# A change to a kernel

A Trainium2 kernel in raw Bass. Each change is traced through the code before it is run; then its result is given, and at the end why.

## The inputs

From the reference program:

~~~python
D_MODEL = 1024
BATCH = 1
SEQ = 512
DEPTH = 1
D_MIX = D_MODEL
GLA_HEADS = 4
GLA_DV = D_MIX // 2 // GLA_HEADS
GLA_DK = GLA_DV // 2
GLA_LOWRANK = 16
GLA_TAU = 16.0
GLA_CHUNK = 64
SWA_HEADS = 8
SWA_KV_HEADS = 2
SWA_HD = (D_MIX - GLA_HEADS * GLA_DV) // SWA_HEADS
SWA_WINDOW = 128
D_FF = 2816
CONV_K = 3
EPS = 1e-6
GLA_Q = GLA_HEADS * GLA_DK
GLA_K = GLA_HEADS * GLA_DK
GLA_V = GLA_HEADS * GLA_DV
GLA_R = GLA_HEADS * GLA_DV
SWA_Q = SWA_HEADS * SWA_HD
SWA_K = SWA_KV_HEADS * SWA_HD
SWA_V = SWA_KV_HEADS * SWA_HD
SPLITS = (GLA_Q, GLA_K, GLA_V, GLA_R, GLA_LOWRANK, SWA_Q, SWA_K, SWA_V)
P_IN = sum(SPLITS)
DEPTH_2 = 2
N_MIXERS = 3
HEAD_DIM = 64
BLOCK = 128
D_FF_2 = 4 * D_MODEL
A_HEADS = D_MODEL // HEAD_DIM
A_GROUPS = ((128, 1, 6), (512, 4, 5), (2048, 16, 5))
B_HEADS = D_MODEL // (2 * HEAD_DIM)
C_HEADS = D_MODEL // HEAD_DIM
C_KV_HEADS = 4
C_GROUP = C_HEADS // C_KV_HEADS
GRID_W = 64
ROPE_THETA = 10000.0
AXIS_ROPE_DIM = HEAD_DIM // 2
def setup_inputs(seed=0):
    out = dict(first_inputs(seed))
    for name, value in second_inputs(seed + 1).items():
        if name != "x":
            out[name + "_2"] = value
    return out
def setup_inputs(seed=0):
    import zlib
    import numpy as np
    out = dict(_drawn_inputs(seed))
    spreads = {}
    factors = {'mix_norm': 3.506,
     'b_alpha': 3.941,
     'gla_norm': 7.061,
     'q_norm': 8.0,
     'k_norm': 8.0,
     'sinks': 17.351,
     'ffn_norm': 4.826,
     'conv_b': 4.433,
     'norm_mix_g_2': 5.208,
     'norm_final_g_2': 8.303,
     'b_lambda_2': 4.96,
     'b_subln_g_2': 64.0,
     'norm_mlp_g_2': 8.0}
    for name, (base, spread) in spreads.items():
        noise = np.random.default_rng([zlib.crc32(name.encode()), seed]).standard_normal(out[name].shape)
        drawn = base * np.exp(spread * noise) if base else spread * noise
        out[name] = __import__('jax').numpy.asarray(drawn.astype(out[name].dtype))
    for name, factor in factors.items():
        out[name] = (out[name] * factor).astype(out[name].dtype)
    return out
~~~

## The kernel

This version passes the check below. Parts that the changes do not touch are left out, as marked.

~~~python
import math
from contextlib import ExitStack
import numpy as np
import concourse.bass as bass
from concourse import mybir
F32 = mybir.dt.float32
F32R = mybir.dt.float32r
ALU = mybir.AluOpType
ACT = mybir.ActivationFunctionType
P = 128
S = 512
D = 1024
KD = D // P
# ... lines 14 to 29 left out
OUT_DVE = 6
# ... lines 31 to 142 left out
def program(nc, x_in, params, consts, buckets, swa_table, weights, pairs, tables, out):
    with ExitStack() as ctx:
        def sb(name, shape, dt=F32):
            return ctx.enter_context(nc.sbuf_tensor(name, shape, dt))
        def sem(name):
            return ctx.enter_context(nc.semaphore(name))
# ... lines 149 to 158 left out
        with nc.sbuf_tensor("y", [P, 2, KD, HS], F32) as y:
            pass
        with nc.sbuf_tensor("xn_raw", [P, 2 * KD, S], F32) as xn_raw:
            pass
        xn_hi = sb("xn_hi", [P, KD, S], F32R)
        xn_lo = sb("xn_lo", [P, KD, S], F32R)
        stage = sb("stage", [P, 2, KD, P])
        w_hi = sb("w_hi", [P, 2, KD, P], F32R)
        w_lo = sb("w_lo", [P, 2, KD, P], F32R)
        with nc.sbuf_tensor("ff_space", [P, 2 * KD, S], F32) as early_space:
            with nc.sbuf_tensor("z", [P, N_IN, S], F32) as z, nc.sbuf_tensor("qkv", [P, 2, 3, S], F32) as qkv, \
                    nc.sbuf_tensor("prob", [P, 2, 2, S], F32) as prob, \
                    nc.sbuf_tensor("v_tok", [P, 2, 2, NQ, P], F32) as v_tok:
                pass
        with nc.sbuf_tensor("arena_raw", [P, 2 * NF1, S], F32) as arena_raw:
            pass
        arena = sb("arena", [P, 2 * NF1, S], F32R)
        v_split = sb("v_split", [P, 2, 2, NQ, P], F32R)
        with nc.sbuf_tensor("bias_slots", [P, 7, S], F32R) as bias_slots:
            pass
        bias = sb("bias", [P, 2, 2, EXT])
        tmp = sb("tmp", [P, 4, S])
        rstd = sb("rstd", [P, S])
        with nc.sbuf_tensor("rstd_slot", [P, S], F32R) as rstd_slot:
            pass
        rstd_h = sb("rstd_h", [P, S])
        con = sb("con", [P, N_CON])
        sm = sb("sm", [P, 2, 8])
        rc = sb("rc", [P, 2, 8])
        es = sb("es", [P, 2, 8])
        lhe = sb("lhe", [P, 2, NQ, 6])
        par = sb("par", [P, N_PAR])
        mean_r = sb("mean_r", [P, P], F32R)
# ... lines 192 to 197 stand in the diff
        up_slots += [v_split[:, a, b].rearrange("p t f -> p (t f)") for a in range(2) for b in range(2)]
        up_slots += [xn_hi[:, 0], xn_hi[:, 1]]
        up_hi = {k: up_slots[2 * i] for i, k in enumerate(SLOT_ORDER)}
        up_lo = {k: up_slots[2 * i + 1] for i, k in enumerate(SLOT_ORDER)}
        def up_raw(q, r):
            if q % 2:
                return stage[:, r].rearrange("p k c -> p (k c)")
            blocks = xn_raw[:, KD + 2 * r:KD + 2 * r + 2] if q else arena_raw[:, 12 + 2 * r:14 + 2 * r]
            return blocks.rearrange("p k s -> p (k s)")
        def up_s3(q):
            return xn_raw[:, 3 - q % 2] if q else arena_raw[:, 10]
        def up_s4(q):
            return xn_raw[:, 4] if q else arena_raw[:, 11]
        p1_copy, u2_copy, u3_copy = rstd[:, 0:HS], rstd[:, HS:S], xn_raw[:, 7, 0:HS]
        f1 = [arena_raw[:, f] for f in range(N_IN_ARENA)] + [xn_raw[:, k] for k in (12, 13, 14, 15, 5, 6)]
        f1_hi = [(w_hi, w_lo)[f // 2 % 2][:, f // 4].rearrange("p (a k) c -> p a (k c)", a=2)[:, f % 2] for f in range(N_EARLY)]
        f1_hi += [bias_slots[:, f - N_EARLY] for f in range(N_EARLY, NF_PLAIN - 1)]
        f1_hi.append(rstd_slot[:])
        f1_lo = [arena[:, f] for f in range(N_EARLY)] + [xn_hi[:, k] for k in (0, 1, 2, 3, 4, 7)] + [xn_lo[:, k] for k in range(2)]
        def down_home(j):
            if j < KD:
                a = N_IN_ARENA + 4 * F_FREE[j % 2]
                return arena[:, a:a + 2], arena[:, a + 2:a + 4]
            if j == KD:
                return arena[:, 20:22], arena[:, 22:24]
            return [v_split[:, a].rearrange("p b t f -> p b (t f)") for a in range(2)]
        def down_hi(t):
            j = t - T_DOWN1
            return w_hi[:, t % 2] if j >= KD + 2 else down_home(j)[0].rearrange("p a (c f) -> p (a c) f", f=P)
        def down_lo(t):
            j = t - T_DOWN1
            return w_lo[:, t % 2] if j >= KD + 2 else down_home(j)[1].rearrange("p a (c f) -> p (a c) f", f=P)
# ... lines 230 to 241 left out
        quad_in = [[prob[:, r].rearrange("p h s -> p (h s)") for r in range(2)],
                   [stage[:, r].rearrange("p k c -> p (k c)") for r in range(2)]]
# ... lines 244 to 247 left out
        FC_LO = 24
        fc_hi = arena[:, 0:14].rearrange("p k s -> p (k s)").rearrange("p (i c s) -> p i c s", i=4, c=7)
        fc_lo = arena[:, FC_LO:FC_LO + 14].rearrange("p k s -> p (k s)").rearrange("p (i c s) -> p i c s", i=4, c=7)
        flat_tmp = tmp[:].rearrange("p a s -> p (a s)")
        outer_sums = flat_tmp[:, 5 * HS:8 * HS].rearrange("p (c s) -> p c s", c=3)[:, 0:3:2]
        oT = z[:, 0:KD, :]
        pT = z[:, KD:2 * KD, :].rearrange("p (h k) s -> p h k s", h=2)
        banks = [ctx.enter_context(nc.psum_tensor(f"bank{i}", [P, S], F32)) for i in range(8)]
        G = banks[0:2]
        SC = banks[2:4]
        TR = banks[4:6]
        OB = banks[6]
        MB = banks[7]
        END_MEAN = (MB, OB)
        R1, R2, R5 = SC, TR[0][:, 0:HS], MB[:, 0:HS]
        SUM_X, SUM_Y = TR[1], OB
        ROOT, T12, B12 = MB, OB, TR[0][:, 0:HS]
        def up_bank(i, p_):
            if i < N_PLAIN:
                return banks[2 * ((N_PLAIN - 1 - i) % 2) + p_]
            return (G, (SUM_X, SUM_Y))[i == NF1 - 1][p_]
        def pcol(name, a=0, b=None):
            s, e = _cols[name]
            return par[:, s + a:(e if b is None else s + b)]
        def ccol(name):
            s, e = _ccols[name]
            return con[:, s:e]
        ident = ccol("ident")
        par_in = sem("par_in")
        con_in, buckets_in = sem("con_in"), sem("buckets_in")
# ... lines 278 to 283 stand in the diff
        tile_done = sem("tile_done")
        evac = [sem(f"evac{i}") for i in range(2)]
        x_in_done = [sem(f"x_in{i}") for i in range(len(X_PARTS))]
        const_ready, acc_zero = sem("const_ready"), sem("acc_zero")
        sq_ready, acc_done, ss_done = sem("sq_ready"), sem("acc_done"), sem("ss_done")
        rstd_ready = sem("rstd_ready")
        glr_made = sem("glr_made")
        glr_done, glr_parts, gate_in = sem("glr_done"), sem("glr_parts"), sem("gate_in")
        gate_abs, gate_log = sem("gate_abs"), sem("gate_log")
        decay_sum, decay_exp, decay_diff, key_exp = sem("decay_sum"), sem("decay_exp"), sem("decay_diff"), sem("key_exp")
        gla_keys = sem("gla_keys")
        turned_in, turned_out = sem("turned_in"), sem("turned_out")
        state_in, state_out = sem("state_in"), sem("state_out")
        gla_a, gla_masked, gla_o, gla_sq, gla_ss = sem("gla_a"), sem("gla_masked"), sem("gla_o"), sem("gla_sq"), sem("gla_ss")
        gla_r, swn_r, post_r = sem("gla_r"), sem("swn_r"), sem("post_r")
        gla_t, gla_hi, gla_lo = sem("gla_t"), sem("gla_hi"), sem("gla_lo")
        gla_last_lo = sem("gla_last_lo")
        gla_queries, gla_x_ready = sem("gla_queries"), sem("gla_x_ready")
        swn_sq, swn_ss, swn_done = sem("swn_sq"), sem("swn_ss"), sem("swn_done")
        swn_hi, swn_lo = sem("swn_hi"), sem("swn_lo")
        gv_sum, gv_steps, gv_ready = sem("gv_sum"), sem("gv_steps"), sem("gv_ready")
        sig_done, gla_ln = sem("sig_done"), sem("gla_ln")
        swa_hi, swa_lo = sem("swa_hi"), sem("swa_lo")
        conv_0, conv_1, conv_2, silu_done, f_made = sem("conv_0"), sem("conv_1"), sem("conv_2"), sem("silu_done"), sem("f_made")
        ffh_ready, ff_ready = sem("ffh_ready"), sem("ff_ready")
        up_moved = sem("up_moved")
        factor_made, factor_low = sem("factor_made"), sem("factor_low")
        out_half = sem("out_half")
        tab_mm, tab_sb, tables_saved = sem("tab_mm"), sem("tab_sb"), sem("tables_saved")
        lam_steps = sem("lam_steps")
# ... lines 314 to 319 left out
        scaled_out, final_ready, final_pool = sem("scaled_out"), sem("final_ready"), sem("final_pool")
# ... lines 321 to 329 left out
        out_sent = sem("out_sent")
# ... lines 331 to 334 left out
        def link(key, eng, ins):
            at[key] += 1
            ins.then_inc(chains[key], 1)
# ... lines 338 to 409 left out
        def _(sp):
            def load(m, p_, first=False):
                if not first:
                    sp.wait_ge(lo_ready, 2 * m + p_ - 1)
                if isinstance(m, int):
                    src = weights[2 * m + p_]
                else:
                    src = weights[bass.ds(2 * m + p_, 1)].rearrange("o p c -> (o p) c")
                sp.dma_start(stage[:, p_].rearrange("p k c -> p (k c)"), src).then_inc(stage_full[p_], 16)
            def loads(t0, t1):
                with sp.Fori(t0 // 2, t1 // 2) as m:
                    for p_ in range(2):
                        load(m, p_)
            def quad_load(q, r):
                if q >= 2:
                    sp.wait_ge(slot_low, UP_LOWS + 5 * (q - 2) + (LO_POOL[HI_S4] if r == 0 else LO_POOL[HI_A22]))
                sp.dma_start(quad_in[q % 2][r], pairs[2 * (Q_UP + q) + r]).then_inc(quad_full[q % 2], 16)
            def mlp2_loads(l):
                for n in range(N_CH):
                    t = T_MLP2[l] + KD * n
                    q = quad_at(l, n)
                    if n:
                        for r in range(2):
                            quad_load(q, r)
                        sp.wait_ge(slot_low, UP_LOWS + 5 * q)
                        loads(t, t + 2)
                    loads(t + 2, t + 4)
                    if n == 0:
                        sp.wait_ge(xn_ready, KD * (4 + 2 * l))
                        for r in range(2):
                            quad_load(q, r)
                    loads(t + 4, t + 8)
                    for r in range(2):
                        sp.wait_ge(lo_ready, t + KD - 1 + r)
                        quad_load(q + 1, r)
                    for j in range(2, QUADS):
                        for r in range(2):
                            quad_load(q + j, r)
                if l == 0:
                    sp.wait_ge(slot_low, UP_LOWS + 5 * quad_at(1, 0))
            def bias_load(core, table, p, q_, used):
                if used is not None:
                    sp.wait_ge(core.maxed, used)
                if core is swa:
                    sp.dma_start(swa_bias[:, q_], table[p]).then_inc(bias_in[q_], 16)
                elif core is dil and not near(p):
                    sp.dma_start(bias[:, q_, :, 3 * P:4 * P], toeplitz(tables[2], p)).then_inc(bias_in[q_], 16)
                else:
                    sp.dma_start(bias[:, q_], toeplitz(table, p)).then_inc(bias_in[q_], 16)
            def x_load(i):
                a, b = X_PARTS[i]
                sp.dma_start(x_space[:, X_AT + a * S:X_AT + b * S], x_in[:, X_AT + a * S:X_AT + b * S]).then_inc(x_in_done[i], 16)
            def first_slab():
                sp.dma_start(stage[:, 0, 0:4].rearrange("p k c -> p (k c)"), weights[0][:, 0:4 * P]).then_inc(first_half, 16)
            first_slab()
            x_load(1)
            x_load(2)
            sp.dma_start(stage[:, 1].rearrange("p k c -> p (k c)"), weights[1]).then_inc(stage_full[1], 16)
            x_load(3)
# ... lines 469 to 476 stand in the diff
            bias_load(swa, swa_table, 2, 0, 8)
            loads(12, 16)
            bias_load(swa, swa_table, 3, 1, 16)
            loads(16, T_MLP1)
            sp.wait_ge(swa.maxed, 8 * 4)
            sp.wait_ge(gla_o, 2)
            sp.dma_start(flat_bias[:, 2 * S:4 * S], buckets).then_inc(buckets_in, 16)
            loads(T_MLP1, T_MLP1 + 4)
            sp.wait_ge(tab_sb, 2)
            for l in range(2):
                for b in range(2):
                    sp.dma_start(tables[l][:, b * S:(b + 1) * S], table_sb[l][32 * b:32 * b + 16]).then_inc(tables_saved, 16)
            sp.dma_start(tables[2], table_sb[0][64:80, 0:256]).then_inc(tables_saved, 16)
            def up_load(q):
                if q == 1:
                    sp.wait_ge(lo_ready, T_DOWN1)
                elif q >= 2:
                    sp.wait_ge(slot_low, UP_LOW_AT[HI_A22, q - 2])
                if q == 2:
                    sp.wait_ge(tile_done, T_DOWN1)
                for r in range(2):
                    sp.dma_start(up_raw(q, r), pairs[2 * q + r]).then_inc(quad_full[q % 2], 16)
            loads(T_MLP1 + 4, T_MLP1 + 8)
            up_load(0)
            loads(T_MLP1 + 8, T_DOWN1)
            for q in range(1, Q_UP):
                up_load(q)
            sp.wait_ge(slot_low, UP_LOW_AT[HI_A22, Q_UP - 1 - (Q_UP % 2)])
            loads(T_DOWN1, T_DOWN1 + KD + 4)
            sp.wait_ge(tile_done, T_DOWN1 + KD)
            for r in range(2):
                quad_load(0, r)
            loads(T_DOWN1 + KD + 4, T_QKV[0])
            for r in range(2):
                sp.wait_ge(lo_ready, T_QKV[0] - 1 + r)
                quad_load(1, r)
            for j in range(2, QUADS):
                for r in range(2):
                    quad_load(j, r)
            sp.wait_ge(tables_saved, 80)
            sp.wait_ge(tile_done, T_QKV[0])
            for p in range(2):
                bias_load(dil, tables[0], p, p, None)
            sp.wait_ge(slot_low, UP_LOWS + 5 * QUADS)
            for l, core in enumerate((dil, dif)):
                T = T_QKV[l]
                loads(T, T + 2)
                if l == 1:
                    sp.wait_ge(dil.maxed, 8 * PAIRS)
                    for p in range(2):
                        bias_load(core, tables[l], p, p, None)
                loads(T + 2, T + 8)
                for p in range(1, PAIRS - 1):
                    bias_load(core, tables[l], p + 1, (p + 1) % 2, 8 * p)
                    a = 3 * p + 5 if l == 1 or p <= NEAR else 2 * p + 8
                    for t in range(T + a, T + a + (3 if l == 1 or p < NEAR else 2)):
                        load(t // 2, t % 2)
                if l == 0:
                    loads(T + 2 * PAIRS + 6, T_MLP2[0] + 2)
# ... lines 536 to 545 stand in the diff
            def split_lo(m, p_):
                pool.wait_ge(hi_ready, 2 * m + p_ + 1)
# ... lines 548 to 554 stand in the diff
                for k in (4 * half, 4 * half + 2):
                    ins = nc.gpsimd.tensor_tensor(w_lo[:, t, k:k + 2], stage[:, t, k:k + 2],
                                                  w_hi[:, t, k:k + 2].bitcast(F32), ALU.subtract)
                if half:
                    ins.then_inc(lo_ready, 1)
            def gla_low(i):
                pool.wait_ge(gla_hi, i + 1)
                nc.gpsimd.tensor_tensor(ff_lo[:, HEAD_AT[i]], gla_x[i], ff_hi[:, HEAD_AT[i]].bitcast(F32),
                                        ALU.subtract).then_inc(gla_lo, 1)
            def swn_low(i):
                pool.wait_ge(swn_hi, i + 1)
                if i:
                    pool.wait_ge(swn_ss, i)
                nc.gpsimd.tensor_tensor(swn_split[:, 1], tmp[:, i % 2], swn_split[:, 0].bitcast(F32),
                                        ALU.subtract).then_inc(swn_lo, 1)
            for t in range(2, T_OUT + 3):
                if t == 7:
                    swn_low(1)
                split_lo(t // 2, t % 2)
                if t - 1 in SUMS_AT and t != 7:
                    swn_low(SUMS_AT.index(t - 1))
            gla_low(0)
            gla_low(1)
            split_lo(T_OUT // 2 + 1, 1)
            split_lo(T_OUT // 2 + 2, 0)
            split_lo(T_OUT // 2 + 2, 1)
            def split_los(t0, t1):
                with pool.Fori(t0 // 2, t1 // 2) as m:
                    for p_ in range(2):
                        split_lo(m, p_)
# ... lines 585 to 640 left out
            def up_low(k, q):
                a1, a2 = up_raw(q, 0), up_raw(q, 1)
                raw = {HI_A11: a1[:, 0:S], HI_A12: a1[:, S:], HI_A22: a2[:, S:], HI_S3: up_s3(q), HI_S4: up_s4(q)}[k]
                pool.wait_ge(slot_high, UP_HIGH_AT[k, q])
                nc.gpsimd.tensor_tensor(up_lo[k], raw, up_hi[k].bitcast(F32), ALU.subtract).then_inc(slot_low, 1)
# ... lines 646 to 649 left out
            def down_low(t):
                for k in range(0, KD if t >= T_DOWN1 + KD else N_EARLY, KD // 4):
                    ks = slice(k, k + KD // 4)
                    ins = nc.gpsimd.tensor_tensor(down_lo(t)[:, ks], stage[:, t % 2, ks], down_hi(t)[:, ks].bitcast(F32), ALU.subtract)
                ins.then_inc(lo_ready, 1)
            def down_split_lo(t):
                pool.wait_ge(hi_ready, t + 1)
# ... lines 657 to 735 left out
            for h in range(2):
# ... lines 737 to 739 left out
                for k in range(OUT_DVE, KD):
                    yk = y[:, 1 - h, k]
                    nc.gpsimd.tensor_tensor(yk, yk, rstd[:, cols], ALU.mult).then_inc(final_pool, 1)
        @block.tensor
        def _(pe):
            skip = [0]
            def tile(m, p_, hi, lo, nk=KD, ready=None, late=None, inside=None, at=3):
                pe.wait_ge(hi_ready, 2 * m + p_ + 1)
                if not (isinstance(m, int) and m == 0):
# ... lines 749 to 752 left out
                def highs(ks, first):
                    for k in ks:
# ... lines 755 to 758 left out
                        pe.matmul(G[p_][:], w_hi[:, p_, k], hi[:, k], start=(first and k == ks[0]), stop=False)
                        mm = pe.matmul(G[p_][:], w_hi[:, p_, k], lo[:, k], start=False, stop=False)
                    return mm
                def lows(ks, last):
                    for k in ks:
                        mm = pe.matmul(G[p_][:], w_lo[:, p_, k], hi[:, k], start=False, stop=(last and k == ks[-1]))
                    return mm
                if inside is not None:
# ... lines 767 to 769 left out
                    pe.wait_ge(lo_ready, 2 * m + p_ + 1)
                    lows(ks, True).then_inc(tile_done, 1)
                elif ready is None and late is None:
                    highs(ks, True).then_inc(hi_free, 1)
                    pe.wait_ge(lo_ready, 2 * m + p_ + 1)
                    lows(ks, True).then_inc(tile_done, 1)
                else:
                    highs(ks[:-1], True)
                    pe.wait_ge(lo_ready, 2 * m + p_ + 1)
# ... lines 779 to 781 left out
            def part(t, hi, lo, ks, first=False, last=False):
                m, p_ = t // 2, t % 2
                if first:
                    pe.wait_ge(hi_ready, t + 1)
                    pe.wait_ge(lo_ready, t + 1)
                    pe.wait_ge(evac[p_], m - skip[0])
                for k in ks:
                    pe.matmul(G[p_][:], w_hi[:, p_, k], hi[:, k], start=(first and k == ks[0]), stop=False)
                    mm = pe.matmul(G[p_][:], w_hi[:, p_, k], lo[:, k], start=False, stop=False)
                if last:
                    mm.then_inc(hi_free, 1)
                for k in ks:
                    mm = pe.matmul(G[p_][:], w_lo[:, p_, k], hi[:, k], start=False, stop=(last and k == ks[-1]))
# ... lines 795 to 818 left out
            def dense(T, t, a, b):
                E, p_ = T // 2 - skip[0], t % 2
                for i in range(a, b):
                    k = i // 2 if i < 2 * KD else i - 2 * KD
                    if i == 0:
                        pe.wait_ge(hi_ready, T + t + 1)
                        pe.wait_ge(evac[p_], E + t // 2)
                    if i == 2 * KD:
                        pe.wait_ge(lo_ready, T + t + 1)
                    mm = pe.matmul(G[p_][:], (w_hi if i < 2 * KD else w_lo)[:, p_, k],
# ... lines 829 to 833 left out
            def out_part(T, E, d, half, ks=None):
# ... lines 835 to 838 left out
                if first:
                    pe.wait_ge(hi_ready, t + 1)
                    pe.wait_ge(evac[dd], E + k0 + d // 2)
                for k in ks:
                    w = w_hi[:, p_, 4 * dd + k - k0]
# ... lines 844 to 847 left out
                pe.wait_ge(lo_ready, t + 1)
                for k in ks:
                    mm = pe.matmul(G[dd][:], w_lo[:, p_, 4 * dd + k - k0], ff_hi[:, k], start=False, stop=(k == k0 + 3))
# ... lines 851 to 965 left out
            def gv_tile(j):
# ... lines 967 to 969 left out
                for kk in range(2):
                    k = 2 * j + kk
                    pe.wait_ge(*((first_hi, 1) if k == 0 else (hi_ready, j + 1)))
                    w = w_hi[:, p_, slabs[kk]].rearrange("p k c -> p (k c)")
# ... lines 974 to 980 left out
                pe.wait_ge(lo_ready, j + 1)
                for kk in range(2):
                    k = 2 * j + kk
                    w = w_lo[:, p_, slabs[kk]].rearrange("p k c -> p (k c)")
# ... lines 985 to 1081 left out
            def up_tile(i, p_):
                m, u = T_MLP1 // 2 + i, up_bank(i, p_)
                pe.wait_ge(hi_ready, 2 * m + p_ + 1)
                if i >= 2:
                    pe.wait_ge(conv_2, 2 * (i - 2) + p_ + 1)
                for k in range(KD):
                    if i == p_ == 0:
                        pe.wait_ge(xn_ready, KD + k + 1)
                    pe.matmul(u[:], w_hi[:, p_, k], xn_hi[:, k], start=(k == 0), stop=False)
                    mm = pe.matmul(u[:], w_hi[:, p_, k], xn_lo[:, k], start=False, stop=False)
                mm.then_inc(hi_free, 1)
                pe.wait_ge(lo_ready, 2 * m + p_ + 1)
                for k in range(KD):
                    mm = pe.matmul(u[:], w_lo[:, p_, k], xn_hi[:, k], start=False, stop=(k == KD - 1))
# ... lines 1096 to 1154 left out
            def down_tile(j):
# ... lines 1156 to 1161 left out
                pe.wait_ge(hi_ready, t + 1)
# ... lines 1163 to 1170 left out
                pe.wait_ge(lo_ready, t + 1)
# ... lines 1172 to 1521 left out
                turn_p(p, 3)
                out_first(4)
                value(p)
                out_first(5)
                out_part(T + 3 * PAIRS, E + 12, 6, 0, [0, 1])
                head_norm(p)
                out_part(T + 3 * PAIRS, E + 12, 6, 0, [2, 3])
                out_first(7)
                pe.wait_ge(post_lo, 2 * PAIRS - 1)
                out_part(T + 3 * PAIRS, E + 12, 0, 1, [4, 5, 6])
                out_part(T + 3 * PAIRS, E + 12, 1, 1, [4, 5])
                pe.wait_ge(post_lo, 2 * PAIRS)
                out_part(T + 3 * PAIRS, E + 12, 0, 1, [7])
                out_part(T + 3 * PAIRS, E + 12, 1, 1, [6, 7])
                for d in range(2, KD):
                    out_part(T + 3 * PAIRS, E + 12, d, 1)
                skip[0] -= WO_HALVES
            def mlp2(l):
                for n in range(N_CH):
                    t = T_MLP2[l] + KD * n
                    if n == 0:
                        tiles(t, t + KD, xn_hi, xn_lo, ready=(xn_ready, KD * (3 + 2 * l), KD), n=3 + 2 * l)
                    else:
                        tiles(t, t + KD, xn_hi, xn_lo)
                    fast_down(l, n)
            layer_a()
            mlp2(0)
            layer_b()
            mlp2(1)
        @block.scalar
# ... lines 1552 to 1561 stand in the diff
            def root(n):
                if n:
                    square_sum_high(n)
                act.wait_ge(ss_done, n + 1)
                link("act", act, act.activation(rstd[:], MB[:], ACT.Ln, bias=eps_col))
                act.activation(rstd[:], rstd[:], ACT.Exp, scale=-0.5).then_inc(rstd_ready, 1)
            def last_square(h, k):
                cols = slice((1 - h) * HS, (2 - h) * HS)
                act.wait_ge(product_added, UP_ADDED + N_PROD * Q_LAST + LAST_ADDS[(("p3", "u3_1"), ("p2", "p4"))[h][k - KD + 2]])
                act.activation(tmp[:, k % 2, cols], x[:, k, cols], ACT.Square).then_inc(sq_ready, 1)
            def last_scaled(h, k):
                cols = slice((1 - h) * HS, (2 - h) * HS)
                act.activation(y[:, 1 - h, k], x[:, k, cols], ACT.Copy, scale=pcol("final", k, k + 1)).then_inc(scaled_out, 1)
            def last_root(h):
                cols = slice((1 - h) * HS, (2 - h) * HS)
                act.wait_ge(ss_done, 6 + h + 1)
                link("act", act, act.activation(rstd_h[:, cols], END_MEAN[h][:, 0:HS], ACT.Ln, bias=eps_col))
                act.activation(END_MEAN[h][:, 0:HS], rstd_h[:, cols], ACT.Exp, scale=-0.5).then_inc(rstd_ready, 1)
            def last_root_copy(h):
                cols = slice((1 - h) * HS, (2 - h) * HS)
                act.activation(rstd[:, cols], rstd_h[:, cols], ACT.Exp, scale=-0.5).then_inc(rstd_ready, 1)
            def load_exp_and_ln():
                act.add_instruction(mybir.InstLoadActFuncSet(name=nc.get_next_instruction_name(), ins=[], outs=[],
                                                             act_func_set_id=6))
            def exps(i):
                p, n = divmod(i, NQ)
                u, c, (a, b) = p % 2, 2 * n, swa.ranges(p, n)
                act.wait_ge(swa.negated, i + 1)
                act.activation(es[:, u, c:c + 2], es[:, u, c:c + 2], ACT.Exp)
                for h in range(2):
# ... lines 1592 to 1632 left out
                act.wait_ge(decay_sum, j + 1)
                last = qkv[:, j, 0].rearrange("p (c t) -> p c t", t=CHUNK)[:, :, CHUNK - 1]
                act.activation(decay[:, j], last, ACT.Exp, scale=1.0 / 16)
                act.activation(qkv[:, j, 1], qkv[:, j, 0], ACT.Exp, scale=-1.0 / 16)
                act.activation(tmp[:, 2 + j], qkv[:, j, 0], ACT.Exp, scale=1.0 / 16).then_inc(decay_exp, 1)
                act.wait_ge(decay_diff, j + 1)
                act.activation(qkv[:, j, 2], qkv[:, j, 2], ACT.Exp, scale=1.0 / 16).then_inc(key_exp, 1)
            def gla_square(i):
                act.wait_ge(gla_o, i // 2 + 1)
                act.activation(gla_rstd[i], gla_bank[i][:], ACT.Square).then_inc(gla_sq, 1)
                act.wait_ge(gla_sq, i + 1)
                act.activation(gla_square_split[i][0], gla_rstd[i], ACT.Copy).then_inc(square_high, 1)
            def gla_root(i):
                act.wait_ge(gla_ss, i + 1)
                act.activation(gla_rstd[i], SC[i % 2][:], ACT.Ln, bias=eps_col, scale=float(D // P)).then_inc(gla_ln, 1)
                act.wait_ge(gla_ln, i + 1)
                act.activation(gla_rstd[i], gla_rstd[i], ACT.Exp, scale=-0.5).then_inc(gla_r, 1)
            def sigmoid(i):
                in_done(Z_GR + i)
                link("act", act, act.activation(gla_sig[i], z[:, Z_GR + i], ACT.Exp, scale=-1.0))
                link("act", act, act.activation(gla_sig[i], gla_sig[i], ACT.Ln, bias=1.0))
                act.activation(gla_sig[i], gla_sig[i], ACT.Exp, scale=-1.0).then_inc(sig_done, 1)
            def gla_high(i):
                act.wait_ge(gla_x_ready, i + 1)
                act.activation(ff_hi[:, HEAD_AT[i]], gla_x[i], ACT.Copy).then_inc(gla_hi, 1)
            def split(t):
                split_hi(t // 2, t % 2)
            def x_high(k):
                for i, (a, b) in enumerate(X_PARTS):
                    if k == a:
# ... lines 1663 to 1676 stand in the diff
            x_high(1)
            x_high(2)
            x_high(3)
            act.wait_ge(stage_full[1], 16)
            act.activation(w_hi[:, 1], stage[:, 1], ACT.Copy).then_inc(hi_ready, 1)
            x_square(0)
            x_square(1)
            x_high(4)
            x_high(5)
            x_square(2)
            split(2)
            x_square(3)
            x_high(6)
            x_high(7)
            x_square(4)
            x_square(5)
            split(3)
            x_square(6)
            x_square(7)
            act.wait_ge(par_in, 16)
            act.wait_ge(const_ready, 1)
            square_sum_high(0)
            act.wait_ge(con_in, 16)
            act.activation(mean_r[:], ccol("mean_d"), ACT.Copy).then_inc(mean_ready, 1)
            act.activation(mean_h[:], ccol("mean_64"), ACT.Copy).then_inc(mean_ready, 1)
            split(4)
            act.wait_ge(gv_sum, 1)
            act.activation(gv_rstd, MB[:, 0:8], ACT.Ln, bias=eps_col).then_inc(gv_steps, 1)
            act.wait_ge(gv_steps, 1)
            act.activation(gv_rstd, gv_rstd, ACT.Exp, scale=-0.5).then_inc(gv_steps, 1)
            split(5)
            root(0)
            act.wait_ge(glr_parts, 1)
            act.activation(glr_split[:, 0], qkv[:, 0, 2], ACT.Copy).then_inc(glr_parts, 1)
            for t in range(N_GV, N_IN):
                if t in TURN_AT and t != 9:
                    copy(2 * TURN_AT.index(t))
                if t in SUMS_AT and t not in (6, 9):
                    swn_square(SUMS_AT.index(t))
                if t == 9:
                    copy(1)
                if t - 1 in SCORE_AT:
                    exps(2 * SCORE_AT.index(t - 1) + 1)
# ... lines 1720 to 1804 left out
            def up_high(k, q):
                a1, a2 = up_raw(q, 0), up_raw(q, 1)
                raw = {HI_A11: a1[:, 0:S], HI_A12: a1[:, S:], HI_A22: a2[:, S:], HI_S1: SUM_Y[:], HI_S2: SUM_X[:],
# ... lines 1808 to 1813 left out
                    act.wait_ge(tile_done, T_DOWN1)
                act.activation(up_hi[k], raw, ACT.Copy).then_inc(slot_high, 1)
            def p1_copied(q):
                act.wait_ge(product_done, N_PROD * q + UP_AT[HI_A11])
                act.wait_ge(*((product_added, 4 * (q - 1) + C_00) if q else (up_moved, N_UP1)))
                act.activation(p1_copy, R1[q % 2][:, 0:HS], ACT.Copy).then_inc(up_moved, 1)
            def p5_copied(q):
                act.wait_ge(product_done, N_PROD * q + UP_AT[HI_S1])
                if q >= N_ASIDE:
                    act.wait_ge(conv_2, 2 * (N_PLAIN + q))
                elif q:
                    act.wait_ge(product_added, 4 * (q - 1) + C_11)
                if q == Q_UP - 1 and q >= N_ASIDE:
                    act.wait_ge(sum_made, N_SUM * q + UP_SUM_LOW[HI_S1])
                act.activation(p5_home(q), R5, ACT.Copy).then_inc(up_moved, 1)
            def u2_copied(q):
                act.wait_ge(product_done, N_PROD * q + UP_AT[HI_S2])
                if q:
                    act.wait_ge(product_added, 4 * (q - 1) + C_01)
                act.activation(u2_copy, R1[q % 2][:, 0:HS], ACT.Copy).then_inc(up_moved, 1)
            def u3_copied(q):
                act.wait_ge(product_done, N_PROD * q + UP_AT[HI_S3])
                if q:
                    act.wait_ge(product_added, 4 * (q - 1) + C_11)
                act.activation(u3_copy, R1[q % 2][:, 0:HS], ACT.Copy).then_inc(up_moved, 1)
            def f_high(f):
                act.wait_ge(f_made, f + 1)
                if f < N_EARLY:
                    act.wait_ge(tile_done, T_DOWN1)
                else:
# ... lines 1844 to 1850 stand in the diff
                    act.wait_ge(hi_free, t - 1)
                act.activation(down_hi(t), stage[:, t % 2], ACT.Copy).then_inc(hi_ready, 1)
            split_hi(T_MLP1 // 2 + 1, 0)
            for i in range(N_PLAIN - 1):
                conv_0_of(i, 0)
                split_hi(T_MLP1 // 2 + i + 1, 1)
                if i == N_PLAIN - 2:
                    act.wait_ge(tables_saved, 80)
                    up_copy(0)
                silu(i)
                conv_0_of(i, 1)
                if i == N_PLAIN - 3:
                    split_hi(T_MLP1 // 2 + i + 2, 0)
                if i in FACTORS_AT:
                    factor_highs(FACTORS_AT.index(i))
                if i < N_PLAIN - 3:
                    split_hi(T_MLP1 // 2 + i + 2, 0)
            up_high(HI_A11, 0)
            up_high(HI_S1, 0)
            up_high(HI_A12, 0)
            conv_0_of(N_PLAIN - 1, 0)
            up_high(HI_S2, 0)
            act.wait_ge(ff_ready, FF_PREP)
            act.wait_ge(factor_low, X_LOWS)
            up_high(HI_S4, 0)
            for q in range(Q_UP):
                i, more = N_PLAIN + q, q + 1 < Q_UP
                if q == 0:
                    p1_copied(0)
                    conv_0_of(i - 1, 1)
# ... lines 1881 to 2265 left out
        def _(dve):
            def low_x(i, k, n, g0):
# ... lines 2268 to 2276 left out
                if not (isinstance(i, int) and n == 0 and i == 0 and k == 0):
# ... lines 2278 to 2315 left out
            def dlink(ins):
                link("dve", dve, ins)
# ... lines 2318 to 2322 left out
            dve.tensor_copy(w_hi[:, 0, 0:4], stage[:, 0, 0:4]).then_inc(first_hi, 1)
# ... lines 2324 to 2599 left out
            def up_sum(q, k):
                a1, a2 = up_raw(q, 0), up_raw(q, 1)
                if k == HI_S1:
# ... lines 2603 to 2605 left out
                    ins = dve.tensor_tensor(SUM_Y[:], SUM_X[:], a2[:, S:], ALU.add)
                elif k == HI_S3:
                    if q >= 2:
                        dve.wait_ge(slot_low, UP_LOW_AT[HI_S3, q - 2])
                    ins = dve.tensor_tensor(up_s3(q), a1[:, 0:S], SUM_X[:], ALU.subtract)
                elif k == HI_S2:
                    dve.wait_ge(sum_made, N_SUM * q + UP_SUM[HI_S3])
                    ins = dve.tensor_tensor(SUM_X[:], SUM_Y[:], a1[:, 0:S], ALU.subtract)
                else:
# ... lines 2615 to 2617 left out
                    ins = dve.tensor_tensor(up_s4(q), a1[:, S:], SUM_X[:], ALU.subtract)
                ins.then_inc(sum_made, 1)
# ... lines 2620 to 2623 left out
            def c_00(q):
                dve.wait_ge(up_moved, moved_at(q, P1_COPY))
                dve.wait_ge(product_done, N_PROD * q + UP_AT[HI_A12])
                dve.wait_ge(conv_2, 2 * (N_PLAIN + q) - 1)
                if q == Q_UP - 1:
                    dve.wait_ge(sum_made, N_SUM * Q_UP)
                dve.tensor_tensor(up_bank(N_PLAIN + q, 0)[:, 0:HS], p1_copy, R2, ALU.add).then_inc(product_added, 1)
# ... lines 2631 to 2645 left out
            for i in range(N_PLAIN - 1):
                scaled(i, 0)
                if i - 1 in FACTORS_AT:
                    factor_lows(FACTORS_AT.index(i - 1))
                conv(i, 0)
                if i in FACTORS_AT:
                    factors_first(FACTORS_AT.index(i))
                scaled(i, 1)
                if i in FACTORS_AT:
                    factors_second(FACTORS_AT.index(i))
                if i < N_PLAIN - 2:
                    conv(i, 1)
            if N_PLAIN - 2 in FACTORS_AT:
                factor_lows(FACTORS_AT.index(N_PLAIN - 2))
            for k in (HI_S1, HI_S3, HI_S2, HI_S4):
                up_sum(0, k)
            scaled(N_PLAIN - 1, 0)
            up_sum_low(0, HI_S1)
            conv(N_PLAIN - 2, 1)
            conv(N_PLAIN - 1, 0)
            scaled(N_PLAIN - 1, 1)
            up_sum_low(0, HI_S2)
            for q in range(Q_UP):
                i, more = N_PLAIN + q, q + 1 < Q_UP
                if q:
                    c_1(q - 1)
                else:
                    conv(i - 1, 1)
                    c_00(0)
                if more:
# ... lines 2676 to 2686 stand in the diff
                    up_sum_low(q + 1, HI_S1)
                    up_sum_low(q + 1, HI_S2)
                c_01(q)
                if EARLY_AT <= q < EARLY_AT + N_EARLY:
                    f_low(q - EARLY_AT)
                conv(i, 0)
            c_1(Q_UP - 1)
            conv(NF1 - 1, 1)
            def quad_sum(q, i):
                a1, a2 = quad_in[q % 2]
                a11, a12, a22 = a1[:, 0:S], a1[:, S:2 * S], a2[:, S:2 * S]
                if i == 0:
                    dve.wait_ge(slot_high, UP_HIGHS + N_HIGH * q + 1)
                    dve.wait_ge(quad_full[q % 2], UP_FULL[q % 2] + 32 * (q // 2 + 1))
                    if q:
                        dve.wait_ge(sum_made, UP_SUMS + N_SUM * q)
                    else:
                        dve.wait_ge(tile_done, T_DOWN1 + KD + 2)
                    ins = dve.tensor_tensor(SUM_Y[:], SUM_X[:], a22, ALU.add)
                elif i == 1:
                    if q:
                        dve.wait_ge(slot_low, UP_LOWS + 5 * (q - 1) + LO_POOL[HI_S3])
                    ins = dve.tensor_tensor(s3_sum, a11, SUM_X[:], ALU.subtract)
                elif i == 2:
                    dve.wait_ge(sum_made, UP_SUMS + N_SUM * q + SUM_AT[HI_S3])
                    ins = dve.tensor_tensor(SUM_X[:], SUM_Y[:], a11, ALU.subtract)
                else:
                    dve.wait_ge(sum_made, UP_SUMS + N_SUM * q + SUM_AT[HI_S2])
                    if q:
                        dve.wait_ge(slot_low, UP_LOWS + 5 * (q - 1) + LO_POOL[HI_S4])
                    ins = dve.tensor_tensor(s4_sum, a12, SUM_X[:], ALU.subtract)
                ins.then_inc(sum_made, 1)
# ... lines 2719 to 3184 left out
            def finish(h, k):
                yk = y[:, 1 - h, k]
                dve.tensor_tensor(yk, yk, END_MEAN[h][:, 0:HS], ALU.mult).then_inc(final_ready, 1)
# ... lines 3188 to 3219 left out
            for k in range(1, OUT_DVE):
                finish(0, k)
            dve.wait_ge(rstd_ready, 9)
            for k in range(OUT_DVE):
# ... lines 3224 to 3332 left out
def kernel(**inputs):
# ... lines 3334 to 3336 left out
    arrays = {
# ... lines 3338 to 3343 left out
        "weights": _weights(i),
# ... lines 3345 to 3353 left out
~~~

## The check

Each version is built for the chip and then run in the instruction-level simulator with its race detector on. The run must end, and the outputs must be finite and agree with the reference within bounds. A version can fail by a data race, a semaphore race, a deadlock, NaN or inf, wrong values, a read of memory that it has not written, or a refusal by the build. The simulator fills memory that was never written with NaN and refuses most reads of bytes that still belong to an earlier tile. The race detector takes semaphore waits and drains, with what follows from them, as order. Queue order serves between TensorE's matmuls and transposes, except in the row-tile case below; on another engine it does not order a compute instruction's write after an earlier compute instruction's read, whatever the distance. It also counts as data races, when nothing orders them, two engines on one PSUM bank and 32-partition quadrant, reads included; two matmuls from different row tiles of one tiling mode into one bank and quadrant; and two Pool instructions in which different Q7 cores both read or both write the same 16 partitions, the cores being counted from each operand's start partition. A wait on an engine's compute instruction covers its earlier compute instructions. Most reads of SBUF or PSUM bytes last written under another tensor's name are refused, padding included.

## Change 1, to the kernel above

~~~diff
--- before.py
+++ after.py
@@ -192,6 +192,7 @@
         mean_h = sb("mean_h", [P, P], F32R)
         ff_hi, ff_lo, zr = arena[:, 0:KD], arena[:, KD:2 * KD], arena[:, 2 * KD:2 * KD + N_IN]
         flat_bias = bias[:].rearrange("p a b c -> p (a b c)")
+        third_raw = arena_raw[:, 16:18].rearrange("p a (k c) -> p (a k) c", c=P)
         factor = arena[:, N_IN_ARENA:2 * NF1].rearrange("p (c a r) s -> p c a (r s)", c=7, a=2)
         factor_parts = [arena_raw[:, 6:10].rearrange("p k s -> p (k s)"), v_tok[:].rearrange("p a b t f -> p (a b t f)")]
         up_slots = [bias_slots[:, k] for k in range(7)] + [rstd_slot[:]]
@@ -278,6 +279,7 @@
         first_half = sem("first_half")
         first_hi = sem("first_hi")
         stage_full = [sem(f"stage_full{i}") for i in range(2)]
+        second_half = sem("second_half")
         hi_ready = sem("hi_ready")
         lo_ready = sem("lo_ready")
         hi_free = sem("hi_free")
@@ -469,8 +471,8 @@
             sp.dma_start(par[:], params).then_inc(par_in, 16)
             x_load(4)
             sp.dma_start(con[:], consts).then_inc(con_in, 16)
-            for p_ in range(2):
-                load(1, p_)
+            sp.dma_start(third_raw.rearrange("p k c -> p (k c)"), weights[2]).then_inc(stage_full[0], 16)
+            load(1, 1)
             for p in range(2):
                 bias_load(swa, swa_table, p, p, None)
             loads(4, 12)
@@ -536,10 +538,9 @@
                 else:
                     loads(T + 3 * PAIRS + 2, T_MLP2[1] + 2)
                 mlp2_loads(l)
-            for h in range(2):
-                for k in (0, 2, 6, 4):
-                    sp.wait_ge(*((final_ready, OUT_DVE * h + k + 2) if k < OUT_DVE else (final_pool, (KD - OUT_DVE) * (h + 1))))
-                    sp.dma_start(out[:, 1 - h, k:k + 2], y[:, 1 - h, k:k + 2]).then_inc(out_sent, 16)
+            for h, a, b in [(0, 0, 1), (0, 1, 3), (0, 6, 8), (0, 3, 6), (1, 0, 2), (1, 2, 4), (1, 6, 8), (1, 4, 6)]:
+                sp.wait_ge(*((final_ready, OUT_DVE * h + b) if b <= OUT_DVE else (final_pool, (KD - OUT_DVE) * (h + 1))))
+                sp.dma_start(out[:, 1 - h, a:b], y[:, 1 - h, a:b]).then_inc(out_sent, 16)
             sp.wait_ge(out_sent, 16 * KD)
         @block.gpsimd
         def _(pool):
@@ -548,7 +549,8 @@
                 pool.wait_ge(tile_done, 2 * m + p_ - 1)
                 for k in range(0, KD, KD // 4):
                     ks = slice(k, k + KD // 4)
-                    ins = nc.gpsimd.tensor_tensor(w_lo[:, p_, ks], stage[:, p_, ks], w_hi[:, p_, ks].bitcast(F32), ALU.subtract)
+                    raw = third_raw if isinstance(m, int) and (m, p_) == (1, 0) else stage[:, p_]
+                    ins = nc.gpsimd.tensor_tensor(w_lo[:, p_, ks], raw[:, ks], w_hi[:, p_, ks].bitcast(F32), ALU.subtract)
                 ins.then_inc(lo_ready, 1)
             for t, half in ((0, 0), (0, 1), (1, 0), (1, 1)):
                 pool.wait_ge(*((first_hi, 1) if t == half == 0 else (hi_ready, t + 1)))
@@ -1552,10 +1554,11 @@
         def _(act):
             skip = [0]
             def split_hi(m, p_, first=False):
-                act.wait_ge(stage_full[p_], 16 * (m + 1))
+                act.wait_ge(stage_full[p_], 16 * (m + p_))
                 if not first:
                     act.wait_ge(hi_free, 2 * m + p_ - 1)
-                act.activation(w_hi[:, p_], stage[:, p_], ACT.Copy).then_inc(hi_ready, 1)
+                raw = third_raw if isinstance(m, int) and (m, p_) == (1, 0) else stage[:, p_]
+                act.activation(w_hi[:, p_], raw, ACT.Copy).then_inc(hi_ready, 1)
             def square_sum_high(n):
                 act.wait_ge(acc_done, KD * (n + 1))
                 act.activation(square_split[:, 0], acc, ACT.Copy).then_inc(norm_high, 1)
@@ -1663,14 +1666,14 @@
                         act.wait_ge(x_in_done[i], 16)
                 act.activation(xn_hi[:, k], x[:, k], ACT.Copy, scale=mix_norm[:, k:k + 1]).then_inc(xh_ready, 1)
             def second_slab():
-                act.wait_ge(stage_full[0], 16)
+                act.wait_ge(second_half, 16)
                 act.activation(w_hi[:, 0, 4:8], stage[:, 0, 4:8], ACT.Copy).then_inc(hi_ready, 1)
             def x_square(k):
                 if k >= 2:
                     act.wait_ge(acc_done, k - 1)
                 act.activation(tmp[:, k % 2], x[:, k], ACT.Square).then_inc(sq_ready, 1)
             act.dma_start(x_space[:, 0:X_AT + S], x_in[:, 0:X_AT + S]).then_inc(x_in_done[0], 16)
-            act.dma_start(stage[:, 0, 4:8].rearrange("p k c -> p (k c)"), weights[0][:, 4 * P:8 * P]).then_inc(stage_full[0], 16)
+            act.dma_start(stage[:, 0, 4:8].rearrange("p k c -> p (k c)"), weights[0][:, 4 * P:8 * P]).then_inc(second_half, 16)
             load_exp_and_ln()
             x_high(0)
             second_slab()
@@ -1844,7 +1847,7 @@
                     act.wait_ge(product_done, N_PROD * Q_UP)
                 act.activation(f1_hi[f], f1[f], ACT.Copy).then_inc(ffh_ready, 1)
             def down_split_hi(t):
-                act.wait_ge(stage_full[t % 2], 16 * (t // 2 + 1))
+                act.wait_ge(stage_full[t % 2], 16 * (t // 2 + t % 2))
                 if t < T_DOWN1 + 2:
                     act.wait_ge(product_done, N_PROD * (Q_UP - 1) + t - T_DOWN1 + 1)
                 else:
@@ -2676,11 +2679,11 @@
                     up_sum(q + 1, HI_S1)
                     up_sum(q + 1, HI_S3)
                     up_sum(q + 1, HI_S2)
-                if q == 1:
-                    c_00(1)
+                if q in (1, 2):
+                    c_00(q)
                 if q:
                     conv(i - 1, 1)
-                if q > 1:
+                if q > 2:
                     c_00(q)
                 if more:
                     up_sum(q + 1, HI_S4)
~~~

### Trace

1. Hunks in order.
 - `third_raw` is a view of `arena_raw[:, 16:18]`, shape [P, 8, 128].
 - New semaphore `second_half`.
 - The SP load of slab 2 goes to `third_raw` on `stage_full[0]`, replacing `load(1, 0)`; `load(1, 1)` stays.
 - The output DMAs are regrouped over `final_ready`, `final_pool` and `out_sent`.
 - Pool `split_lo` picks `third_raw` for (1,0).
 - ACT `split_hi` does the same and changes its `stage_full` threshold.
 - The second half of slab 0 signals `second_half`.
 - `down_split_hi` changes its threshold.
 - DVE issues `c_00(2)` ahead of `conv(i - 1, 1)`.

2. Shapes. Two blocks of 512 fp32 with "p a (k c) -> p (a k) c" give 8 slabs of 128, contiguous, 4 KiB per partition. `third_raw.rearrange("p k c -> p (k c)")` is 1024 wide, the same as `weights[2]`. ACT reads fp32 and writes `w_hi` as before. Pool has both inputs in SBUF and keeps `ks` slices of two slabs. No space is added.

3. Who owns these bytes? `early_space` has 16 blocks and `z` is allocated behind it. `arena_raw` is allocated after both are released, so blocks 16:18 lie on `z[:, 0:2]`. The DMA writes under the name `arena_raw`, and both readers use `arena_raw`, so no name changes between write and read.

4. Can `z[:, 0:2]` be written before slab 2 is consumed? `gv_tile(j)` walks `k = 2 * j + kk`, the contraction index, so the four tiles 0..3 build one result over k = 0..7. Evacuation has to follow tile 3. Tile 2 does `pe.wait_ge(lo_ready, j + 1)`, which is 3. Pool raises that after its third slab, having first waited `hi_ready` 3 from ACT. Both readers of `third_raw` are therefore finished before any later tile is evacuated into `z`. The homes of `acc` and `square_split` are in left-out lines, and no printed line puts them in blocks 16:18.

5. Does `stage_full[0]` count right? Old: slab 0 gives 16, slab 2 gives 32. New: slab 2 gives 16, slab 4 gives 32, slab 2m gives 16m. `16 * (m + p_)` yields 16 for m=1, p=0 and 32 for m=2. For p=1, slab 1 still gives 16 through the explicit wait, slab 3 needs 16*(1+1)=32, and slab 5 needs 48. In `down_split_hi`, even t needs 16*(t//2) and odd t needs 16*(t//2+1), the same rule. Printed `stage_full` waits are all covered: `second_slab` now waits `second_half` 16, raised only by the ACT DMA of slab 0's upper half.

6. Could two DMAs in flight share `stage_full[0]`? The Trainium skill's DMA page warns that completions of a second DMA can fill the count of a first. Here `load(2, 0)` first waits `lo_ready` 2*2+0-1 = 3. Pool reached 3 after `hi_ready` 3, which needed the full 16 from slab 2. Only one DMA is in flight at a time.

7. The removed `load(1, 0)` took a wait on `lo_ready` 1 with it. That wait guarded `stage[:, 0]` against overwrite, and slab 2 no longer writes there. The next writer of `stage[:, 0]` is slab 4 with `lo_ready` 3. Pool's slab 0 passes waited `first_hi` 1 and `hi_ready` 1, so the DVE copy, ACT `second_slab` and Pool reads of slab 0 all precede it. `load(1, 1)` still waits `lo_ready` 2.

8. Do both engines choose `third_raw` exactly once? ACT `split(2)` calls `split_hi(1, 0)` with a Python int. Pool's loop starts with t=2, giving `split_lo(1, 0)`. Loop variables of `Fori` start at higher tiles. Slab 3 has p_=1 and takes `stage[:, 1]`. The choice agrees on both sides.

9. Output. h=0: (0,1) waits `final_ready` 1, (1,3) waits 3, (6,8) waits `final_pool` 2, (3,6) waits 6. h=1: 8, 10, `final_pool` 4, 12. Chunks cover 0..8 once in each half. `for k in range(1, OUT_DVE): finish(0, k)` runs in order after k=0, which stands in a left-out line; the second half runs 0..5, to a total of 12. Count n therefore names block n-1 in the first half and block n-7 in the second. Eight DMAs give 128, matching `16 * KD`.

10. DVE order at q=2: now `c_1(1)`, up sums for q=3, `c_00(2)`, `conv(i-1, 1)`. `c_00` waits `conv_2` 2*(N_PLAIN+2)-1, which is block i-1 with p=0: 2*(N_PLAIN+1)+0+1, the same number. `conv(i, 0)` at the end of trip q=1 issued it. So the wait does not need the conv now behind it, and the bank `G[0]` is free of its old contents. `conv(i-1, 1)` uses `G[1]`. `product_added` keeps its order c_1(1), c_00(2), c_01(2), since conv raises other semaphores.

11. Could ACT close a cycle at q=2? `c_00(2)` needs `p1_copied(2)`, which waits `product_done` and `product_added` from `c_00(1)`, both ahead. `p5_copied(q)` for q >= N_ASIDE waits `conv_2` 2*(N_PLAIN+q), exactly the conv that moved behind. A cycle would need ACT to run `p5_copied(2)` before `p1_copied(2)`, with N_ASIDE at most 2. At q=0 `p1_copied(0)` comes first, and the highs start with HI_A11 ahead of HI_S1. The later ACT order and N_ASIDE are left out, so this stays a residual risk and not a finding.

12. For q=3 onward `if q > 2` leaves the old order, and q=1 is unchanged. No trip issues `c_00` twice or omits it.

13. Weighing: the semaphore renumbering closes, the staging alias closes, and the output counts close. The riskiest new access is the slab 2 DMA into bytes later owned by `z`; `pe.wait_ge(lo_ready, j + 1)` in tile 2 with the contraction spread over four tiles closes it. The remaining doubt is ACT's unseen order around `p5_copied(2)`. The forecast is that the version passes.

Verdict before the run: it passes the check (chance of passing: 77 in 100).

### Result

The version failed with a data race.

~~~text
RaceCondition: Single-core race (core 0)
WRITE(w_hi) without proper synchronization with prior op READ(w_hi) which is Pool instruction #6, but this WRITE is only synchronized with Pool instructions through #4.
Prior Instruction I-1076 :  PL TensorTensor wait:S[first_hi]>=1 out=[dt.float32r@w_lo_set:[[2048, 128], [1, 256]]] in=[dt.float32@stage_set:[[2048, 128], [1, 256]], dt.float32@w_hi_set:[[2048, 128], [1, 256]]] op=AluOpType.subtract 
Current Instruction I-14281 : ACT Activation wait:S[hi_free]>=1 out=[dt.float32r@w_hi_set:[[2048, 128], [1, 1024]]] in=[dt.float32@arena_raw_set+8192:[[22528, 128], [1, 1024]], 0, 1, 0] func=ActivationFunctionType.Copy  update:S[hi_ready]++1
~~~

## Trying a fix

The write is ACT's `split_hi(1, 0)`: it waits `hi_free` 1, reads `arena_raw` at element 8192 (`third_raw`) and writes all 1024 columns of `w_hi[:, 0]`. Pool instruction #6 is slab 0's first subtraction, waiting `first_hi` 1 and reading 256 columns of it. `hi_free` 1 covers only TensorE's reads. Before the change, `load(1, 0)` waited `lo_ready` 1, so `stage_full[0]` also told ACT that Pool had finished slab 0. The new DMA of `weights[2]` has no such wait; step 7 followed its loss only for `stage[:, 0]`. ACT must have `lo_ready` 1 before `split(2)`. A wait on SP would serve too, but would undo the early load. Slab 3 and later slabs still get this order from waits in `load`, so their splits need none.

~~~diff
--- before.py
+++ after.py
@@ -1688,4 +1688,5 @@
             x_high(5)
             x_square(2)
+            act.wait_ge(lo_ready, 1)
             split(2)
             x_square(3)
~~~

Pool raises `lo_ready` to 1 with its last subtraction of slab 0, so the wait covers instruction #6 and the three after it. ACT already issued `second_slab`, which Pool needs, and formerly depended on the same count through the DMA, so no cycle is added. No count or space changes. The early DMA into `arena_raw[:, 16:18]`, ACT's unseen order at the moved `c_00(2)` and left-out `stage_full` waits remain the risks of a hidden second fault. Chance of passing: 83 in 100.

The patched version passed the check.

The run confirms the missing order between Pool's slab 0 reads and `split(2)`; the patched version was not run on a chip. The wait cures the fault and keeps every hunk of the change. It gives up the overlap of `split(2)`, and of ACT's work queued behind it, with Pool's slab 0 subtractions. The wait could also stand inside `split_hi`, for (1, 0). No run tested the output regrouping or the moved `c_00(2)` alone.

## Why change 1 failed

A write to a buffer must be ordered after the last read of it by each engine that reads it. The architecture page of the Trainium skill says that engines synchronise only through semaphores and that unsynchronised access to the same memory is a real hazard. On a chip a late Pool could subtract slab 2's high part from slab 0's raw values; whether it does depends on timing.

The trace in hindsight. Step 7 went wrong. It found that the removed `load(1, 0)` "took a wait on `lo_ready` 1 with it", then assumed "That wait guarded `stage[:, 0]` against overwrite", and checked later writers of `stage` alone. The buffer that `split_hi(1, 0)` overwrites was not on its list.

Listing the waits left in front of that write would have shown the gap: `stage_full[0]` at 16, now from an ungated DMA, and `hi_free` at 2*1+0-1 = 1. `gv_tile` places its `lo_ready` wait after the loop of high products, and its `hi_free` increment likely stands before that wait, in left-out lines. Neither ACT wait then stands for Pool's slab 0 subtractions.

Step 13 repeated the miss by calling the bytes of `third_raw` the riskiest new access. The doubt in step 11 about `p5_copied(2)` is not a fault on this check: the patched version keeps that DVE order and passes. The counts in steps 5, 9 and 10 hold on recount.

To carry over. When a load moves to a fresh buffer and its guarding wait is dropped, list every buffer which that wait protected through the load's completion semaphore. That includes the split buffer the consumer overwrites, as well as the load's old destination.
